# A change to a kernel

A Trainium2 kernel in raw Bass. Each change is traced through the code before it is run; then its result is given, and at the end why.

## The inputs

From the reference program:

~~~python
D_MODEL = 1024
BATCH = 1
SEQ = 512
DEPTH = 2
GRID_W = 64
CTX_LEN = 256
CONV_DIM = 512
CONV_K = 31
ML_HEADS = 4
ML_HEAD_DIM = 128
ML_DIM = ML_HEADS * ML_HEAD_DIM
ML_CHUNK = 128
MLA_HEADS = 8
QK_NOPE = 64
QK_ROPE = 32
V_HEAD = 64
Q_LORA = 768
KV_LORA = 256
ROPE_THETA = 10000.0
ROPE_FREQ = QK_ROPE // 4
MLA_SCALE = (QK_NOPE + QK_ROPE) ** -0.5
Q_BLOCK = 128
D_FF = 4 * D_MODEL
N_BRANCH = 3
LN_EPS = 1e-5
COLS = (2 * CONV_DIM, 3 * ML_DIM, ML_DIM, 4 * ML_HEADS, Q_LORA, KV_LORA, QK_ROPE, N_BRANCH * D_MODEL)
IN_SPLITS = tuple(int(s) for s in np.cumsum(COLS)[:-1])
N_IN = int(sum(COLS))
OFF_GIF = COLS[0] + COLS[1] + COLS[2]
DEPTH_2 = 1
PLE_DIM = 256
D_MIX = D_MODEL
W_GRP = D_MIX // 4
N_HEADS_GRP = 4
HEAD_DIM = W_GRP // N_HEADS_GRP
GMLP_CHUNK = 128
RGLRU_CONV = 4
RGLRU_C = 8.0
HGRN_CHUNK = 64
POOL_WINDOWS = (2, 4, 8, 16)
D_FF_2 = 2816
FFN_CONV = 3
EPS = 1e-6
COLS_A = 2 * W_GRP
COLS_B = 2 * W_GRP
COLS_C = 4 * W_GRP
COLS_D = W_GRP
OFF_B = COLS_A
def setup_inputs(seed=0):
    out = dict(first_inputs(seed))
    for name, value in second_inputs(seed + 1).items():
        if name != "x":
            out[name + "_2"] = value
    return out
def setup_inputs(seed=0):
    import zlib
    import numpy as np
    out = dict(_drawn_inputs(seed))
    spreads = {}
    factors = {'ctx': 6.951,
     'c_ctx': 6.052,
     'b_mod': 5.621,
     'b_dw': 8.0,
     'conv_norm_g': 8.0,
     'conv_norm_b': 8.0,
     'mlstm_norm_g': 8.0,
     'q_norm_g': 8.0,
     'w_uq': 8.0,
     'kv_norm_g': 8.0,
     'w_ukv': 3.712,
     'w_mla_out': 3.668,
     'b_out': 8.0,
     'b1': 8.0,
     'b2': 8.0,
     'norm1_g_2': 3.866,
     'a_ln_g_2': 128.163,
     'a_ln_b_2': 125.559,
     'b_ba_2': 154.335,
     'b_bx_2': 58.915,
     'c_norm_g_2': 86.627,
     'norm2_g_2': 13.272,
     'ffn_conv_b_2': 13.236,
     'norm3_g_2': 200.0,
     'final_g_2': 24.188,
     'a_bs_2': 17.13,
     'b_conv_b_2': 20.849,
     'd_scale_2': 13.355,
     'p_2': 8.0,
     'w_pe_2': 8.0,
     'w_pg_2': 8.0}
    for name, (base, spread) in spreads.items():
        noise = np.random.default_rng([zlib.crc32(name.encode()), seed]).standard_normal(out[name].shape)
        drawn = base * np.exp(spread * noise) if base else spread * noise
        out[name] = jnp.asarray(drawn.astype(out[name].dtype))
    for name, factor in factors.items():
        out[name] = (out[name] * factor).astype(out[name].dtype)
    return out
~~~

## The kernel

This version passes the check below. Parts that the changes do not touch are left out, as marked.

~~~python
from contextlib import ExitStack
import numpy as np
import concourse.bass as bass
from concourse import mybir
F32 = mybir.dt.float32
F32R = mybir.dt.float32r
I32 = mybir.dt.int32
ALU = mybir.AluOpType
ACT = mybir.ActivationFunctionType
AX = mybir.AxisListType
P = 128
D = 1024
KT = D // P
TX, TC = 512, 256
T = TX + TC
NTX, NT = TX // P, T // P
# ... lines 17 to 22 left out
MLA_HEADS, NOPE, ROPE, VH = 8, 64, 32, 64
PAIRS = MLA_HEADS // 2
# ... lines 25 to 30 left out
BIG = 1e30
OFF_CONV, OFF_QKV, OFF_O, OFF_GIF = 0, 1024, 2560, 3072
OFF_CQ, OFF_CKV, OFF_KR, OFF_GATES = 3088, 3856, 4112, 4144
SLOTS = 4
# ... lines 35 to 41 stand in the diff
class Signal:
    def __init__(self, sem):
        self.sem, self.before = sem, 0
    def at(self, k):
        return self.before + k
    def passed(self, k):
        self.before += k
class Run:
    def __init__(self, name, first, groups, loads, body, split, split_first, looped, kts=None):
        self.kts = kts or [KT] * body
        self.name, self.first, self.groups, self.loads, self.body = name, first, groups, loads, body
        self.looped = looped
        self.split, self.split_first = split, split_first
        self.split_total = sum(split[g % body] for g in range(groups))
# ... lines 56 to 61 left out
def constants():
    ident = np.eye(P, dtype=np.float32)
    s, t = np.arange(P)[:, None], np.arange(P)[None, :]
    late = np.where(s > t, np.float32(BIG), np.float32(0))
    halves = (s // HD2 == t // HD2).astype(np.float32)
    misc = np.zeros((P, 4 * P + 4), np.float32)
    rope = np.zeros((P, 2 * TX + P), np.float32)
# ... lines 69 to 86 left out
    base = np.concatenate([ident, late, halves, misc], 1)
# ... lines 88 to 125 left out
    last = [(n, rows(v), 0) for n, v in one.items()]
# ... lines 127 to 140 left out
    runs, core.runs = [], {}
    def add(name, groups, loads, body=4, split=True, looped=True, kts=None):
        before = runs[-1] if runs else None
        run = Run(name, before.first + before.groups if runs else 0, groups, loads, body,
                  [split] * body if isinstance(split, bool) else split,
                  before.split_first + before.split_total if runs else 0,
                  looped and groups // body >= 3 and split in (True, False), kts)
        runs.append(run)
        core.runs[name] = run
# ... lines 150 to 176 left out
                return block(tiled(a["w_mod"][layer]), g * P)(slot)
# ... lines 178 to 205 left out
    core.run_list = runs
    core.n_groups = runs[-1].first + runs[-1].groups
def load_weights(core, sp, upto):
    for run in core.run_list:
# ... lines 210 to 213 left out
        def load(i, q, n_of_i):
            slot = (run.first + q) % SLOTS
            n = run.first + q + n_of_i
            sources = run.loads(core.ring[:, slot, :], i, q)
            if not isinstance(n, int) or n >= SLOTS:
                sp.wait_ge(core.weights_used.sem, n - SLOTS + 1)
            for dst, src in sources[:2]:
                sp.dma_start(dst, src).then_inc(core.weights_landed[slot], 16)
            for dst, src in sources[2:]:
                sp.dma_start(dst, src).then_inc(core.rope_weights.sem, 16)
# ... lines 224 to 227 left out
        bodies = (hi - j) // body
# ... lines 229 to 236 left out
    core.loaded = max(core.loaded, min(upto, core.n_groups))
def prefetch(core, sp, *names):
    last = core.runs[names[-1]]
# ... lines 240 to 251 left out
    at = order.index(q) - LEAD
    if isinstance(i, int) and i == 0 and at < 0:
        split = [r.first + g for r in core.run_list for g in range(r.groups) if r.split[g % r.body]]
        at = split.index(run.first + q) - LEAD
# ... lines 256 to 268 left out
    for r, run in enumerate(runs):
# ... lines 270 to 288 left out
def bodies(eng, n, before=0):
    for i in range(before):
        yield i, False
    if n > before + 1:
        with eng.Fori(before, n - 1) as i:
            yield i, False
    yield n - 1, True
def ahead(core, act, run, i, q, last):
    order = [x for x in range(run.body) if run.split[x]]
    at = order.index(q) + LEAD
# ... lines 299 to 310 left out
def gemm(core, f, width=T):
    return bank(core, 2 * f, width)
def product(core, pe, run, i, q, use, f, high, low, kts=KT, width=T, first=True, last=True, m=P, ready=None, cuts=None, between=None, late=0, ks=None, done=True):
# ... lines 314 to 325 left out
        for a, b, at in cuts:
# ... lines 327 to 330 left out
        for a, b, at in cuts:
# ... lines 332 to 346 left out
def paired_products(core, pe, run, q, use, f, high, low, ready, width=T, cuts=None, between=None):
# ... lines 348 to 350 left out
    weights = [[w[:, split_slot(run, q + g), :].rearrange("p (k c) -> p k c", c=P) for w in (core.ring_high, core.ring_low)]
               for g in range(2)]
    def with_high(g, k):
        for a, b, at in cuts:
# ... lines 355 to 358 left out
        for a, b, at in cuts:
# ... lines 360 to 376 left out
        if between is not None and k in between:
# ... lines 378 to 391 left out
def view(core, at, n, width=T):
# ... lines 393 to 401 left out
HEADS_OUT = NT * 512 + 9 * NT * 4
# ... lines 403 to 412 left out
def col(core, name, k=0, n=1):
    return core.vec[:, core.cols[name] + k:core.cols[name] + k + n]
POOL_SHARE, ACT_SHARE = 4, 7
class FirstModulation:
    def __init__(self, core, a, near):
        self.core, self.w = core, tiled(a["w_mod"][0])
        far = core.arena[:, len(core.row_tiles) * P:len(core.row_tiles) * P + 2 * KT * 4 * P].rearrange(
            "p (m k j c) -> p m k j c", m=2, k=KT, j=2)
        self.blocks = [(near, far)[m // 2][:, m % 2] for m in range(4)]
        self.in_rows = [bank(core, 5 + kind, P) for kind in range(2)]
        self.sums = bank(core, 7, 32)
        self.rows = core.arena[:, 9472:9472 + 8 * P].rearrange("p (n c) -> p n c", c=P)
        self.loaded = [core.flag(f"first_mod_loaded{m}") for m in range(4)]
        self.made, self.copied, self.turned, self.ready = (core.flag("first_mod_" + n) for n in (
            "rows_made", "rows_copied", "rows_turned", "ready"))
    def load(self, sp, m):
        for kind in range(2):
            at = kind * D + 2 * m * P
            sp.dma_start(self.blocks[m][:, :, kind, :], self.w[:, :, at:at + 2 * P]).then_inc(self.loaded[m].sem, 16)
# ... lines 432 to 451 left out
        v, mod = self.core.nc.vector, self.core.mod[0]
# ... lines 453 to 464 left out
    def passed(self):
        for flag in self.loaded:
            flag.passed(32)
        for flag, k in ((self.made, 8), (self.copied, 8), (self.turned, 4), (self.ready, 8)):
            flag.passed(k)
# ... lines 470 to 483 left out
    first = core.first = FirstModulation(core, a, near)
    in_first = 6 * P
    def turn_of(n):
        at = (4 + 2 * (n % 2)) * 512
        return core.ps[:, at:at + D]
    def vector_turn(n):
        at = n * P if n < 6 else 1024 + (n - 6) * P
# ... lines 491 to 518 left out
        sp.dma_start(core.base, a["base"]).then_inc(base_in.sem, 16)
# ... lines 520 to 579 left out
    for flag in tokens_in:
        flag.passed(16)
    for flag, k in ((turned, NT), (token_copied, 2 * NT), (vectors_turned, 1), (vectors_copied, 2),
                    (pool_loaded, 16 * n_vec(0, POOL_SHARE)), (act_loaded, 16 * n_vec(POOL_SHARE, ACT_SHARE)),
                    (sp_loaded, 16 * n_vec(ACT_SHARE, len(tiles)))):
        flag.passed(k)
def mod_rows_pair(core, pe, run, i, q, rows):
    weights = [core.ring[:, landed(core, pe, run, i, q + g), :].rearrange("p (k c) -> p k c", c=P) for g in range(2)]
    for half in range(KT // 2):
        for j in range(COND_TILES):
            k = 2 * half + j % 2
            mm = pe.matmul(rows[j * COND_ROWS:(j + 1) * COND_ROWS], core.cond[:, k, :], weights[j // 2][:, k, :], start=(half == 0),
                           stop=(half == KT // 2 - 1))
            if half == KT // 2 - 1 and j % 2:
                mm.then_inc(core.weights_used.sem, 1)
# ... lines 595 to 598 left out
def mod_finish(core, dve, l, lo, hi, sums):
    added, mod = core.flag("mod_added"), core.mod[l]
    n, count = hi - lo, 1
    core.nc.vector.tensor_tensor(mod[:, lo:hi, :], sums.rearrange("p (f j) -> p f j", j=2),
                                 col(core, f"b_mod{l}", lo, n).unsqueeze(2).to_broadcast([P, n, 2]), ALU.add).then_inc(added.sem, 1)
    dve.wait_ge(added.sem, added.at(1))
    for at in (8, 32):
        if lo <= at < hi:
            core.nc.vector.tensor_scalar(mod[:, at:at + 8, :], mod[:, at:at + 8, :], 1.0, None, ALU.add).then_inc(added.sem, 1)
            count += 1
    added.passed(count)
POOL_TILES = (1, 3, 5)
class Features:
    def __init__(self, core, high, low):
        self.core, self.high, self.low = core, high, low
        self.made, self.high_made, self.ready = core.flag("features_made"), core.flag("features_high_made"), core.flag("features_ready")
        self.pool_ready = core.flag("features_ready_from_pool")
# ... lines 616 to 640 left out
    def passed(self, n, from_pool=0):
        self.made.passed(n)
        self.high_made.passed(n)
        self.ready.passed(n - from_pool)
        self.pool_ready.passed(from_pool)
# ... lines 646 to 648 left out
        mod = self.core.mod[l]
# ... lines 650 to 689 left out
    def passed(self):
        self.made.passed(KT - len(self.act_tiles))
        self.made_by_act.passed(len(self.act_tiles))
        self.high_made.passed(KT)
        self.ready.passed(KT)
# ... lines 695 to 706 left out
    def __init__(self, core):
        base = core.gates
        self.maximum, self.mrow = base[:, 0:T], base[:, T:T + 32]
        self.colv = base[:, T + 32:T + 224].rearrange("p (d k c h) -> p d k c h", d=2, k=4, c=NT)
        self.decay = base[:, T + 224:T + 272].rearrange("p (d h c) -> p d h c", d=2, h=4)
        self.rd, self.both = [slice(0, 4), slice(32, 36)], slice(0, 36)
GATES = T + 272
def project_stage(core, l, seam=None):
    nc, both = core.nc, l == 0
    wx = T if both else TX
    runs = {n: core.runs[f"{n}{l}"] for n in ("conv", "cq", "ckv", "small", "o", "qkv")}
# ... lines 718 to 731 left out
    conv = conv_view(core)
# ... lines 733 to 840 left out
            act.wait_ge(used.sem, group_done(core, *group("conv", 2 * q)))
# ... lines 842 to 951 left out
            dve.wait_ge(used.sem, group_done(core, *group("conv", 2 * q + 1)))
# ... lines 953 to 1071 left out
    for flag, k in ((squared, 8), (half_summed, 1), (spread_summed, 1), (spread_copied, 2), (totals_ready, 1), (logged, 2), (rstd_step, 10),
                    (scaled, 8), (cleared, 2), (gate_step, 4), (log_ready, 1), (rows_turned, 1), (row_step, core.gate_rows),
                    (args_ready, 8), (row_exp, 4), (cols_turned, 1)):
# ... lines 1075 to 1077 left out
class SquareSum:
    def __init__(self, core, dve, tmp):
        self.nc, self.dve, self.tmp, self.total, self.step = core.nc, dve, tmp, core.square_sum, core.flag("square_step")
        self.nc.vector.memset(self.total, 0.0).then_inc(self.step.sem, 1)
    def add(self, x, n, before=0):
# ... lines 1083 to 1086 left out
class TokenScale:
    def __init__(self, core, rstd, half, squares, count=D, name="token"):
        self.core, self.rstd, self.half, self.squares, self.count = core, rstd, half, squares, count
        self.summed, self.logged, self.step = (core.flag(f"{name}_{n}") for n in ("summed", "logged", "step"))
# ... lines 1091 to 1093 left out
        pe.matmul(self.squares, self.core.ones, self.core.square_sum, start=True, stop=True).then_inc(self.summed.sem, 1)
# ... lines 1095 to 1109 left out
    def passed(self):
        self.summed.passed(1)
        self.logged.passed(1)
        self.step.passed(5)
def attention_stage(core, l):
    nc, both = core.nc, l == 0
    run = core.runs[f"heads{l}"]
# ... lines 1117 to 1123 left out
    at = NT * MLA_HEADS * VH
# ... lines 1125 to 1138 left out
        "v_copied", "v_copied_by_act", "rounded", "rough_scored", "max_ready", "rows_turned", "rows_copied", "odd_rows_copied", "scored", "exp_ready",
        "added", "attended", "totaled", "result_copied", "totals_copied", "inverted", "divided")}
# ... lines 1141 to 1147 stand in the diff
    conv_total, conv_norm = gemm(core, 3, wz), {n: core.flag("at_conv_" + n) for n in (
# ... lines 1149 to 1152 left out
    place = {"kr": 2, "qr0": 0, "qr1": 1, "qn0": 2, "perm0": 0, "perm1": 1, "qn1": 0, "qn2": 1, "qn3": 2, "k0": 3, "k1": 2, "k2": 3,
# ... lines 1154 to 1156 left out
    def at_group(kind, n):
        g = HEAD_GROUPS[l].index((kind, n))
        return g // 4, g % 4
    def projected(eng, name):
        if name in last_use:
            eng.wait_ge(core.weights_used.sem, group_done(core, run, *at_group(*last_use[name])))
# ... lines 1163 to 1165 left out
    steps_of = [(p, i) for p in range(PAIRS) for i in range(items)]
# ... lines 1167 to 1170 left out
    def unit_at(p, i, j):
# ... lines 1172 to 1180 stand in the diff
    inverse_at_last = {0: [(0, 0)], 1: [(0, 1)], 2: [(1, 0)]} if both else {0: [(0, 0)], 1: [(0, 1)]}
# ... lines 1182 to 1187 left out
    def _(pe):
        def weights(kind, n):
# ... lines 1190 to 1196 left out
        def turn_mods(b):
            pe.wait_ge(mod_copied.sem, mod_copied.at(b + 1))
            return turn_mod_rows(core, pe, lambda pair: mod_rows, 1, mod_sums[:, 4 * b:4 * b + 4])
# ... lines 1200 to 1319 left out
        def total(p, ctx):
# ... lines 1321 to 1325 left out
            for j in range(2):
                source, to = (ctx_sums[j], last_totals if last_ctx else totals[:, 0:TC]) if ctx else (sums[j], totals)
# ... lines 1328 to 1353 left out
        for g, (p, i) in enumerate(steps_of):
            first, second = unit_at(p, i, 0), unit_at(p, i, 1)
# ... lines 1356 to 1367 left out
            if g in mod_steps:
# ... lines 1369 to 1373 left out
                mod_rows_pair(core, pe, run, *at_group("mod", 2 * b), mod_in)
# ... lines 1375 to 1384 stand in the diff
            projected(act, f"qr{r}")
# ... lines 1386 to 1489 left out
    def _(dve):
# ... lines 1491 to 1534 left out
        def close_attended(p):
            n = closings * p + closings
            to, width, lo, source = (recip_ctx, TC, TX, ctx_result) if both else (recip, TX, 0, result)
# ... lines 1538 to 1547 left out
        def invert_last(ctx, which):
# ... lines 1549 to 1553 left out
            to, source = (recip_ctx, last_totals) if ctx else (recip, totals)
            nc.vector.reciprocal(to[:, a:b], source[:, a:b]).then_inc(s["inverted"].sem, 1)
        def divide_last(ctx):
            p = PAIRS - 1
            dve.wait_ge(s["inverted"].sem, s["inverted"].at(inverses * p + 2 + ctx))
            by, width, lo, source = (recip_ctx, TC, TX, ctx_result) if ctx else (recip, TX, 0, result)
            nc.vector.tensor_tensor(out[:, p, lo:lo + width], source, by, ALU.mult).then_inc(s["divided"].sem, 1)
        def copy_mods(b):
            dve.wait_ge(core.weights_used.sem, group_done(core, run, *at_group("mod", 2 * b + 1)))
            nc.vector.tensor_copy(mod_rows, mod_in).then_inc(mod_copied.sem, 1)
# ... lines 1564 to 1605 left out
        for g, (p, i) in enumerate(steps_of):
            if i == items - 1 and p + 1 < PAIRS:
                row_copy(p + 1, 0)
            first, second = unit_at(p, i, 0), unit_at(p, i, 1)
# ... lines 1610 to 1623 left out
                row_copy(p, 1)
            for ctx, which in (inverse_at if p + 1 < PAIRS else inverse_at_last).get(i, []) if p else []:
# ... lines 1626 to 1647 stand in the diff
                    ("rope_step", 4), ("q_rotated", 2), ("even_copied", 8), ("odd_copied", 8), ("v_copied", 3), ("v_copied_by_act", 3),
                    ("one_ready", 2), ("rounded", 4 * PAIRS), ("rough_scored", PAIRS * len(units)), ("max_ready", PAIRS * len(units)),
                    ("rows_turned", row_sets * PAIRS), ("rows_copied", row_sets * PAIRS), ("odd_rows_copied", row_sets * PAIRS), ("scored", 2 * len(steps_of)),
# ... lines 1651 to 1654 left out
def mlstm_stage(core, l, hidden):
    nc, both = core.nc, l == 0
# ... lines 1657 to 1664 left out
    at = R_CQ
# ... lines 1666 to 1676 left out
    at = R_GIF - 2 * 532
# ... lines 1678 to 1682 left out
    ident, late = core.picks[:, 0, :], core.picks[:, 1, :]
    corner = [(ident, late), (late, ident)]
    steps = [(d, CHUNK_ORDER[d][j], both or CHUNK_ORDER[d][j] < NTX) for j in range(NT) for d in range(2)]
    n_steps = len(steps)
# ... lines 1687 to 1695 left out
    assert not any(fresh[n] for n in by_dve)
# ... lines 1697 to 1884 left out
    def _(dve):
        for i, source in enumerate((core.ident, core.late)):
            nc.vector.tensor_copy(core.picks[:, i, :], source).then_inc(s["picks_ready"].sem, 1)
# ... lines 1888 to 1929 left out
    def divide_late(dve, j):
# ... lines 1931 to 1934 left out
        for h in range(4):
            nc.vector.scalar_tensor_tensor(hs[:, c, h, :], num[k % 2][:, h, 0:P], den[k % 2][:, 8 + h:9 + h], hs[:, c, h, :],
# ... lines 1937 to 1942 stand in the diff
        self.core, self.l, self.s, self.hs, self.mean_var, self.shift, self.sigo = core, l, s, hs, mean_var, shift, sigo
        self.mla, self.mla_out, self.ntk, self.n_outs, self.n_steps, self.n_added = mla, mla_out, ntk, n_outs, n_steps, n_added
        self.of_act, self.late_moments, self.turns = of_act, late_moments, (0, 1, 3, 2)
        self.last_denominator, self.divide_late = last_denominator, divide_late
        self.copied = core.flag("ml_attention_copied")
# ... lines 1948 to 1951 left out
    def late_banks_free(self, pe):
        s, no = self.s, self.n_outs
        pe.wait_ge(s["num_ready"].sem, s["num_ready"].at(no))
        pe.wait_ge(s["state_ready"].sem, s["state_ready"].at(4 * (self.n_steps - 2)))
# ... lines 1956 to 1967 left out
    def free_branch(self, act, k):
        s = self.s
        if k == 0:
            act.wait_ge(self.copied.sem, self.copied.at(4))
            act.wait_ge(s["state_ready"].sem, s["state_ready"].at(4 * (self.n_steps - 2)))
# ... lines 1973 to 1999 left out
    def turn(self, pe, use):
        s, free = self.s, self.core.tile_free
        for i, h in enumerate(self.turns):
            done, k = (s["scaled_by_act"], self.of_act.index(h)) if h in self.of_act else (s["scaled"], (0, 3).index(h))
            pe.wait_ge(done.sem, done.at(self.ntk * (k + 1)))
# ... lines 2005 to 2010 left out
            mm.then_inc(s["h_turned"].sem, 1)
    def gate(self, dve):
        s, w = self.s, self.ntk * P
        for i, h in enumerate(self.turns):
            dve.wait_ge(s["h_turned"].sem, s["h_turned"].at(i + 1))
            self.core.nc.vector.scalar_tensor_tensor(self.sigo[:, h, 0:w], gemm(self.core, i % 2, w), col(self.core, f"ml_g{self.l}", h),
                                                     self.sigo[:, h, 0:w], ALU.mult, ALU.mult).then_inc(s["h_gated"].sem, 1)
    def passed(self):
        s, no, ntk, n_steps = self.s, self.n_outs, self.ntk, self.n_steps
        self.copied.passed(4)
        for name, k in (("k_turned", NT), ("k_copied", NT), ("cleared", 3), ("v_turned", 4), ("v_copied", 4), ("picks_ready", 3),
                        ("maxima_ready", 4), ("scored", no), ("decay_ready", 4 * no), ("p_ready", no), ("kw_ready", n_steps - 2),
                        ("products", n_steps), ("attended", no), ("inter_scaled", 4 * no), ("num_ready", no),
                        ("state_ready", 4 * (n_steps - 2)), ("den_step", 3 * no), ("out_added", self.n_added), ("last_added", 8), ("counted", 4 * ntk),
# ... lines 2025 to 2031 stand in the diff
    branches = [{"mla": view(core, A_MLA, 4), "conv": conv_view(core), "mlstm": view(core, A_SIGO, 4)}[n] for n, _, _ in BRANCHES]
    merged = view(core, 0, KT)
    sig, prod = view(core, A_VA, 2), view(core, A_VA + 2 * T, 2)
    y_high, y_low = core.y.operands()
    high_made, split_made = core.flag("branch_high_made"), core.flag("branch_split_made")
# ... lines 2037 to 2040 left out
    norm = core.head_norm
    h_gated = norm.s["h_gated"]
# ... lines 2043 to 2048 stand in the diff
        low_parts(core, pool, *runs, made=LEAD)
    @block.tensor
    def _(pe):
# ... lines 2052 to 2054 left out
        for b, run in enumerate(runs):
# ... lines 2056 to 2060 left out
            def branch_ready(k):
                pe.wait_ge(split_made.sem, split_made.at(4 * b + k + 1))
# ... lines 2063 to 2073 left out
    def _(act):
# ... lines 2075 to 2078 left out
        for b, run in enumerate(runs):
# ... lines 2080 to 2082 left out
            for k in range(4):
                if b == 0:
                    norm.free_branch(act, k)
# ... lines 2086 to 2091 stand in the diff
                    act.wait_ge(used.sem, group_done(core, run, i, f))
                    act.wait_ge(multiplied.sem, multiplied.at(8 * b + f + 1) + 2 * i)
                    at = core.cols[f"b_gates{l}"] + 8 * BRANCHES[b][1] + f
                    act.activation(sig[:, f, 0:w], gemm(core, f, w), ACT.Sigmoid,
                                   bias=core.vec[:, bass.ds(i * 2 + at, 1)]).then_inc(gated.sem, 1)
# ... lines 2097 to 2102 left out
        def round_merged(k):
            act.wait_ge(merged_step.sem, merged_step.at(8 + k + 1))
            act.activation(core.u.high[:, k, 0:w], merged[:, k, 0:w], ACT.Copy).then_inc(merged_high.sem, 1)
# ... lines 2106 to 2115 left out
    def _(dve):
# ... lines 2117 to 2126 left out
        for b, run in enumerate(runs):
            for k in range(4):
                if b == 0 and k == 1:
                    norm.divide_late(dve, 1)
# ... lines 2131 to 2137 stand in the diff
                        for k in range(3 * f, 3 * f + 3):
# ... lines 2139 to 2151 stand in the diff
                norm.gate(dve)
            else:
# ... lines 2154 to 2159 stand in the diff
    high_made.passed(12)
    split_made.passed(12)
# ... lines 2162 to 2168 left out
def scale_residual(core, act, l, g, bias, spans, after=None):
    ready = core.flag("gated_bias_ready")
    act.wait_ge(ready.sem, ready.at(1))
    for k in range(KT):
        if after is not None:
            after(k)
        for j, (a, b) in enumerate(spans):
# ... lines 2176 to 2184 stand in the diff
    x_ready()
# ... lines 2186 to 2191 left out
class Seam:
    def __init__(self, core, l, following, ranges, tiles, cols, gains, spans, first_gain, first_bias):
        self.core, self.nc, self.l, self.following, self.ranges = core, core.nc, l, following, ranges
# ... lines 2195 to 2199 left out
        self.gain, self.bias = (gains[:, j * n:(j + 1) * n].rearrange("p (k j) -> p k j", j=spans) for j in range(2))
# ... lines 2201 to 2217 left out
        at = 5 * 512 + TC if j == 2 else 7 * 512 + 8 * j
        return self.core.ps[:, at + t:at + t + n]
    def col(self, j, h):
        t = self.tokens[h]
        return self.cols[:, 8 * j + t[0]:8 * j + t[0] + len(t)]
# ... lines 2223 to 2308 left out
        at = 1 + 8 * h
# ... lines 2310 to 2339 left out
        act.activation(self.col(4, h), self.col(2, h), ACT.Sqrt, bias=self.core.eps[:, 0:1]).then_inc(self.s["root"].sem, 1)
    def evict_late(self, dve):
        run, (a, b) = self.core.runs[f"mlp{self.l}"], self.ranges[1]
# ... lines 2343 to 2370 left out
        gain, bias = self.scalars(k, 0)
# ... lines 2372 to 2374 left out
            .then_inc(self.s["made"].sem, 1)
# ... lines 2376 to 2393 left out
    def make(self, dve, h, tiles, last=False):
        for k in tiles:
            self.scale(dve, h, k)
            if k + 4 - h < KT:
                self.center(dve, h, k + 4 - h)
            if h == 0 and k in self.by_dve:
                self.make_by_dve(dve, k)
            if k:
                self.low(dve, h, k - 1)
        if last:
            self.low(dve, h, KT - 1)
# ... lines 2405 to 2417 left out
    def finish(self, act, k):
        for h, (a, b) in enumerate(self.ranges):
            if h == 0 and k in self.by_dve:
                self.wait(act, "made", self.by_dve.index(k) + 1)
            x = self.core.x[:, k, a:b]
            ins = act.activation(x, x, ACT.Identity, scale=col(self.core, f"ln2_g{self.l}", k), bias=col(self.core, f"ln2_b{self.l}", k))
        ins.then_inc(self.s["x_made"].sem, 1)
    def passed(self):
        n = len(self.ranges)
        for name, k in (("half_done", 2 * (n - 1)), ("shift_summed", 1), ("total", 5 + n), ("y_made", 6 + 2 * n), ("squared", 6 + 2 * n),
                        ("square_step", 5 + n), ("evicted_late", 2 * (n - 1)), ("summed", n), ("cols_summed", n), ("squares_summed", n),
                        ("chain", 1 + 8 * n), ("root", n), ("spread", n), ("centered", KT * n), ("scaled", KT * n), ("high", KT * n),
                        ("made", len(self.by_dve)), ("made_by_act", KT * n - len(self.by_dve)), ("ready", KT * n),
                        ("weight_low", n - 1), ("gains", 2 if self.first_bias is None else 3), ("x_made", KT)):
            self.s[name].passed(k)
class GateRates:
    def __init__(self, core):
        self.core, self.nc = core, core.nc
        self.step, self.exped, self.count = core.flag("gate_rate_step"), core.flag("gate_rate_exped"), 0
        self.lb, self.oml, self.lt = (core.small[:, 2 * n:2 * n + 2] for n in range(3))
        self.rate, self.neg = core.small[:, 48:50], core.small[:, 50:52]
        self.e, self.z, self.z2, self.series = (core.small[:, 52 + 2 * n:54 + 2 * n] for n in range(4))
        self.lam, self.c_lb = col(core, "b_lam", 0, 2), col(core, "c_lb", 0, 2)
# ... lines 2441 to 2473 left out
    def __init__(self, core, seam, rstd, cols):
        self.core, self.nc, self.seam, self.rstd = core, core.nc, seam, rstd
        self.mean, self.half, self.first, self.exact = (cols[:, 4 * n:4 * n + 4] for n in range(4))
        self.sums, self.wide = seam.col_sum(2, 0, NTX), bank(core, 7, TX)
        self.s = {n: core.flag("ts_" + n) for n in ("squared", "added", "summed", "root", "step", "spread", "rstd")}
# ... lines 2479 to 2527 left out
    def passed(self):
        for name, k in (("squared", KT), ("added", KT - 1), ("summed", 1), ("root", 1), ("step", 6), ("spread", 1), ("rstd", 1)):
            self.s[name].passed(k)
SEAM = 64
SUMS_AFTER = (4, 5)
def out_mlp_stage(core, l, seam):
# ... lines 2534 to 2637 left out
    def _(act):
        scale_residual(core, act, l, 2, f"b_out{l}", spans)
        act.wait_ge(s["gain_step"].sem, s["gain_step"].at(3))
        for n, source in enumerate((gain, bias)):
            act.activation(u.high[:, :, w + n * ns:w + (n + 1) * ns], source, ACT.Copy).then_inc(s["gain_step"].sem, 1)
# ... lines 2643 to 2668 left out
        act.activation(mean[:, 0:w], gemm(core, 2, w), ACT.Copy, scale=1.0 / D).then_inc(s["mean_ready"].sem, 1)
# ... lines 2670 to 2684 left out
        for i, last in bodies(act, quarters, 1):
# ... lines 2686 to 2698 left out
            for q in range(KT):
# ... lines 2700 to 2705 left out
                columns = seam.ranges[0] if q >= KT - 2 else (0, w)
# ... lines 2707 to 2713 left out
                    act.activation(core.eps[:, 3:4], core.eps[:, 0:1], ACT.Sqrt)
# ... lines 2715 to 2721 stand in the diff
        norm_gain, norm_bias = (col(core, f"ln1_{n}{l}", 0, KT).unsqueeze(2).to_broadcast([P, KT, ns]) for n in "gb")
        mod = core.mod[l]
        nc.vector.tensor_tensor(gain, mod[:, 32:40, 0:ns], norm_gain, ALU.mult).then_inc(step.sem, 1)
        nc.vector.tensor_tensor(bias, mod[:, 32:40, 0:ns], norm_bias, ALU.mult).then_inc(step.sem, 1)
        dve.wait_ge(step.sem, step.at(2))
        nc.vector.tensor_tensor(bias, bias, mod[:, 24:32, 0:ns], ALU.add).then_inc(step.sem, 1)
# ... lines 2728 to 2751 left out
        for k in range(KT):
# ... lines 2753 to 2764 left out
            if 0 < k < KT - 1:
                for t in made(k - 1):
                    add_square(t)
                for t in made(k):
# ... lines 2769 to 2775 stand in the diff
        dve.wait_ge(ready.sem, ready.at(2))
        nc.vector.scalar_tensor_tensor(res_bias, norm_bias, ALPHA, core.gated_bias[:, :, 0:ns], ALU.mult, ALU.add).then_inc(step.sem, 1)
        step = s["var_step"]
        dve.wait_ge(s["summed"].sem, s["summed"].at(1))
        nc.vector.scalar_tensor_tensor(half[:, 0:w], gemm(core, 2, w), 1.0 / D, shift[:, 0:w], ALU.mult, ALU.subtract).then_inc(step.sem, 1)
# ... lines 2781 to 2784 left out
        nc.vector.scalar_tensor_tensor(var[:, 0:w], gemm(core, 3, w), 1.0 / D, half[:, 0:w], ALU.mult, ALU.subtract).then_inc(step.sem, 1)
# ... lines 2786 to 2789 left out
        def evict(i, q):
            cols, to = cols_of[own(i, q)], pre_of[own(i, q)]
            dve.wait_ge(used.sem, group_done(core, run, i, q))
            nc.vector.tensor_scalar(cols[:, 0:ns], extra(q % 2)[:, 0:ns], -1.0, None, ALU.mult).then_inc(s["cols_made"].sem, 1)
# ... lines 2794 to 2814 left out
        for i, last in bodies(dve, quarters, 1):
# ... lines 2816 to 2829 left out
            for q in range(KT):
# ... lines 2831 to 2852 left out
                add_branch(q, 40, lambda: dve.wait_ge(free[q % 2].sem, free[q % 2].at(4 + 4 + q // 2 + 1) + 8 * i), 1 if split_here else ns)
# ... lines 2854 to 2871 left out
LEVELS = 7
# ... lines 2873 to 3804 left out
def build(nc, a, out):
    core = Core()
    core.nc = nc
    with ExitStack() as ctx:
        def sb(name, shape):
            return ctx.enter_context(nc.sbuf_tensor(name, shape, F32))
# ... lines 3811 to 3817 left out
        done = []
# ... lines 3819 to 3824 left out
        core.ring_high, core.ring_low = (ctx.enter_context(nc.sbuf_tensor(f"weights_{part}", [P, LEAD, SLOT], F32R))
# ... lines 3826 to 3828 left out
        def space(stack, name, n, side="left"):
            return stack.enter_context(nc.sbuf_tensor(name, [P, n], F32, side=side))[:, :]
        def features(stack, name, n, width, kind=Features, side="left"):
            return kind(core, *(stack.enter_context(nc.sbuf_tensor(f"{name}_{part}", [P, n, width], F32R, side=side))[:, :, :]
# ... lines 3833 to 3863 left out
        with ExitStack() as layers:
# ... lines 3865 to 3875 left out
            for l in range(DEPTH):
                w, late = (T, TX) if l == 0 else (TX, TX)
                with ExitStack() as branches:
                    core.conv = space(branches, f"conv{l}", ARENA - A_CONV)
                    with ExitStack() as outer:
# ... lines 3881 to 3891 left out
                        core.picks = outer.enter_context(nc.sbuf_tensor(f"triangles{l}", [P, 2, P], F32R))[:, :, :]
                        attention_stage(core, l)
                        next_block()
                        core.retire([n for n in signals if n.startswith(("at_", "first_mod_", "tokens_", "vectors_"))])
# ... lines 3896 to 3904 stand in the diff
                    core.seam = space(inner, f"seam{l}", SEAM)
                    core.u = features(inner, f"mlp_u{l}", KT, T + 4)
# ... lines 3907 to 3924 left out
_INS = [
# ... lines 3926 to 3931 left out
def kernel(**inputs):
# ... lines 3933 to 3935 left out
    from concourse.bass_utils import run_bass_kernel_spmd as _run
# ... lines 3937 to 3943 stand in the diff
    out = nc.dram_tensor("out", (1, TX, D), F32, kind="ExternalOutput").ap()
    build(nc, aps, out)
    return _run(nc, [arrays], core_ids=[0]).results[0]["out"]
~~~

## The check

Each version is built for the chip and then run in the instruction-level simulator with its race detector on. The run must end, and the outputs must be finite and agree with the reference within bounds. A version can fail by a data race, a semaphore race, a deadlock, NaN or inf, wrong values, a read of memory that it has not written, or a refusal by the build. The simulator fills memory that was never written with NaN and refuses most reads of bytes that still belong to an earlier tile. The race detector takes semaphore waits and drains, with what follows from them, as order. Queue order serves between TensorE's matmuls and transposes, except in the row-tile case below; on another engine it does not order a compute instruction's write after an earlier compute instruction's read, whatever the distance. It also counts as data races, when nothing orders them, two engines on one PSUM bank and 32-partition quadrant, reads included; two matmuls from different row tiles of one tiling mode into one bank and quadrant; and two Pool instructions in which different Q7 cores both read or both write the same 16 partitions, the cores being counted from each operand's start partition. A wait on an engine's compute instruction covers its earlier compute instructions. Most reads of SBUF or PSUM bytes last written under another tensor's name are refused, padding included.

## Change 1, to the kernel above

~~~diff
--- before.py
+++ after.py
@@ -35,7 +35,9 @@
 GROUP = P
 SLOT = KT * GROUP
 MOD_FIRST = 16
-MOD_HEAD = [[(0, n) for n in range(MOD_FIRST, 48)] + [(1, n) for n in range(MOD_FIRST)], [(1, n) for n in range(MOD_FIRST, 48)]]
+MOD_HEAD = [[(1, n) for n in range(MOD_FIRST)], []]
+MOD_PLACES = 4
+MOD_AT = {1: [(1, 2), (2, 3), (2, 3), (2, 3)], 2: [(2, 3), (2, 3), (2, 2), (0, 0)]}
 LEAD = 2
 BRANCHES = [("mla", 2, "w_mla_out"), ("conv", 0, "w_conv_out"), ("mlstm", 1, "w_mlstm_out")]
 COND_TILES, COND_ROWS = 4, 32
@@ -1141,7 +1143,7 @@
     rough, scores, result, totals = gemm(core, 0), [bank(core, 2 + j, TX) for j in range(2)], bank(core, 4, TX), bank(core, 5, TX)
     ctx_result, rows, mod_bank = core.ps[:, TX + TC:2 * TX], bank(core, 6, TX), bank(core, 7, 512)
     n_mods = len(MOD_HEAD[l])
-    mod_in, mod_sums = mod_bank[:, 0:P], mod_bank[:, 512 - 2 * n_mods:]
+    mod_in, mod_sums = mod_bank[:, 0:P], mod_bank[:, 512 - 2 * MOD_FIRST:]
     mod_copied, mod_turned = core.flag("modulation_rows_copied"), core.flag("modulation_turned")
     z, wz = conv_view(core), wq
     squares, partial, mean, half = keys_of[0:4], keys_of[0], keys_of[0], keys_of[1]
@@ -1172,9 +1174,8 @@
         return units_of.get(i, (None, None))[j] if p + 1 < PAIRS else None
     def adds_until(p, i, j):
         return p * adds_of_pair + 2 * (max(i, 1) - 1) + j + 1
-    usual, at_last, after = ((0, 1, 2, 3, 4, 5), (0, 1, 2, 3, 6), 1) if both else ((1, 2, 3, 4), (1, 2), 2)
-    mod_steps = [g for g, (p, i) in enumerate(steps_of) if i in (usual if p + 1 < PAIRS else at_last)]
-    n_steps = len(mod_steps) + after
+    mod_steps = [g for g, (p, i) in enumerate(steps_of) if both and i in (2, 4)]
+    n_steps = len(mod_steps)
     assert 2 * n_steps == n_mods
     halves = [(0, TC), (TC, TX)]
     inverse_at = {0: [(0, 0)], 2: [(0, 1)], 4: [(1, 0)]} if both else {0: [(0, 0)], 5: [(0, 1)]}
@@ -1375,10 +1376,8 @@
             if i == 0 and both:
                 turn_rows(p, 1)
         attend(len(steps_of) - 1)
-        for b in range(len(mod_steps), n_steps):
-            turn_mods(b - 1)
-            mod_rows_pair(core, pe, run, *at_group("mod", 2 * b), mod_in)
-        turn_mods(n_steps - 1).then_inc(mod_turned.sem, 1)
+        if both:
+            turn_mods(n_steps - 1).then_inc(mod_turned.sem, 1)
     @block.scalar
     def _(act):
         def raw_queries(r):
@@ -1626,22 +1625,19 @@
                 invert(p - 1, ctx, which)
         if not both:
             invert_last(0, 0)
-            copy_mods(n_steps - 2)
         invert_last(0, 1)
         divide_last(0)
-        copy_mods(n_steps - 1)
         if both:
             invert_last(1, 0)
             divide_last(1)
-        dve.wait_ge(mod_turned.sem, mod_turned.at(1))
-        mod_finish(core, dve, l, MOD_FIRST, 48, mod_sums[:, 0:2 * (48 - MOD_FIRST)])
-        if both:
-            mod_finish(core, dve, l + 1, 0, MOD_FIRST, mod_sums[:, 2 * (48 - MOD_FIRST):])
+            dve.wait_ge(mod_turned.sem, mod_turned.at(1))
+            mod_finish(core, dve, l + 1, 0, MOD_FIRST, mod_sums)
     for name, k in (("spread_summed", 2), ("copied", 2), ("totals_ready", 2), ("centered", 4), ("squared", 4), ("logged", 1), ("step", 5),
                     ("scaled", 4)):
         c[name].passed(k)
-    mod_copied.passed(n_steps)
-    mod_turned.passed(1)
+    if both:
+        mod_copied.passed(n_steps)
+        mod_turned.passed(1)
     core.rope_loaded.passed(16)
     core.rope_weights.passed(64)
     for name, k in (("projected", len(steps)), ("kr_step", 2), ("kr_rotated", 1), ("kr_copied", MLA_HEADS), ("raw_copied", 2),
@@ -1937,6 +1933,73 @@
                                            ALU.mult, ALU.add).then_inc(s["last_added"].sem, 1)
     core.head_norm = HeadNorm(core, l, s, hs, mean_var, shift, sigo, mla, mla_out, ntk, len(outs), n_steps, pool_steps[outs[-1]],
                               heads_of_act, lambda dve: moments(dve, stat_late), lambda dve: denominator(dve, n_steps - 1), divide_late)
+class LateModulation:
+    def __init__(self, core, l, a, heads_out):
+        self.core, self.l, self.n = core, l, 2 if l == 0 else 1
+        self.sources = [a["c"], a["c_ctx"].rearrange("(o n) -> o n", o=1)][:self.n]
+        self.weights = a["w_mod_columns"][l].rearrange("(g p) k -> g p k", p=P)
+        self.groups = range(MOD_FIRST, 48)
+        self.cond = heads_out[:, 0:2 * D].rearrange("p (j k) -> p j k", k=D)
+        self.out = heads_out[:, 2 * D:3 * D]
+        self.places = [core.conv[:, i * D:(i + 1) * D] for i in range(MOD_PLACES)]
+        self.landed = [core.flag(f"late_mod_landed{i}") for i in range(MOD_PLACES)]
+        self.cond_landed, self.opened, self.cond_made, self.made = (core.flag("late_mod_" + n) for n in (
+            "conditions_landed", "conditions_opened", "conditions_made", "made"))
+        self.until, done = {}, 0
+        for b in (1, 2):
+            for i in range(4):
+                for f in range(2):
+                    self.until[b, i, f] = done, min(done + MOD_AT[b][i][f], len(self.groups))
+                    done = self.until[b, i, f][1]
+        assert done == len(self.groups)
+        self.sent = 0
+    def load_conditions(self, sp, h_turned):
+        sp.wait_ge(h_turned.sem, h_turned.at(4))
+        for j, source in enumerate(self.sources):
+            sp.dma_start(self.cond[:, j, :], source.to_broadcast([P, D])).then_inc(self.cond_landed.sem, 16)
+    def load(self, sp, upto, split_made):
+        for m in range(self.sent, min(upto, len(self.groups))):
+            if m == 0:
+                sp.wait_ge(split_made.sem, split_made.at(8))
+            elif m == MOD_PLACES - self.n:
+                sp.wait_ge(self.cond_made.sem, self.cond_made.at(self.n))
+            if m >= MOD_PLACES:
+                sp.wait_ge(self.made.sem, self.made.at(self.n * (m - MOD_PLACES + 1)))
+            sp.dma_start(self.places[m % MOD_PLACES], self.weights[self.groups[m]]).then_inc(self.landed[m % MOD_PLACES].sem, 16)
+        self.sent = max(self.sent, min(upto, len(self.groups)))
+    def open_conditions(self, act, split_made):
+        act.wait_ge(self.cond_landed.sem, self.cond_landed.at(16 * self.n))
+        act.wait_ge(split_made.sem, split_made.at(8))
+        for j in range(self.n):
+            act.activation(self.places[MOD_PLACES - 1 - j], self.cond[:, j, :], ACT.Sigmoid).then_inc(self.opened.sem, 1)
+    def make_conditions(self, dve):
+        for j in range(self.n):
+            dve.wait_ge(self.opened.sem, self.opened.at(j + 1))
+            self.core.nc.vector.tensor_tensor(self.cond[:, j, :], self.cond[:, j, :], self.places[MOD_PLACES - 1 - j], ALU.mult)\
+                .then_inc(self.cond_made.sem, 1)
+    def make(self, dve, b, i, f):
+        first, last = self.until[b, i, f]
+        for m in range(first, last):
+            place, g = m % MOD_PLACES, self.groups[m]
+            dve.wait_ge(self.landed[place].sem, self.landed[place].at(16 * (m // MOD_PLACES + 1)))
+            if m == 0:
+                dve.wait_ge(self.cond_made.sem, self.cond_made.at(self.n))
+            for j in range(self.n):
+                out = self.places[place] if j == self.n - 1 else self.out
+                if out is self.out and m:
+                    dve.wait_ge(self.made.sem, self.made.at(self.n * (m - 1) + 1))
+                self.core.nc.vector.tensor_tensor_reduce(out, self.places[place], self.cond[:, j, :], 1.0,
+                                                         col(self.core, f"b_mod{self.l}", g), ALU.mult, ALU.add,
+                                                         self.core.mod[self.l][:, g, j:j + 1]).then_inc(self.made.sem, 1)
+    def finish(self, dve):
+        mod, done = self.core.mod[self.l], self.n * len(self.groups)
+        dve.wait_ge(self.made.sem, self.made.at(done))
+        self.core.nc.vector.tensor_scalar(mod[:, 32:40, 0:self.n], mod[:, 32:40, 0:self.n], 1.0, None, ALU.add).then_inc(self.made.sem, 1)
+        dve.wait_ge(self.made.sem, self.made.at(done + 1))
+        for i, flag in enumerate(self.landed):
+            flag.passed(16 * len(self.groups[i::MOD_PLACES]))
+        for flag, k in ((self.cond_landed, 16 * self.n), (self.opened, self.n), (self.cond_made, self.n), (self.made, done + 1)):
+            flag.passed(k)
 class HeadNorm:
     def __init__(self, core, l, s, hs, mean_var, shift, sigo, mla, mla_out, ntk, n_outs, n_steps, n_added, of_act, late_moments,
                  last_denominator, divide_late):
@@ -2025,7 +2088,7 @@
                         ("averaged", 4 * ntk), ("root_ready", 1), ("std_ready", 1), ("shifted", 1), ("scaled", 2 * ntk),
                         ("scaled_by_act", 2 * ntk), ("h_turned", 4), ("h_gated", 4)):
             s[name].passed(k)
-def merge_stage(core, l):
+def merge_stage(core, l, late):
     nc, both = core.nc, l == 0
     w = T if both else TX
     runs = [core.runs[f"{n} branch{l}"] for n, _, _ in BRANCHES]
@@ -2043,6 +2106,16 @@
     block = core.block
     @block.sync
     def _(sp):
+        for b, run in enumerate(runs):
+            for i in range(4):
+                load_weights(core, sp, run.first + 4 * i + 4)
+                if b and i:
+                    late.load(sp, late.until[b, i - 1, 0][1] + MOD_PLACES, split_made)
+                elif b == 2:
+                    late.load(sp, late.until[1, 3, 0][1] + MOD_PLACES, split_made)
+                elif b:
+                    late.load_conditions(sp, norm.s["h_turned"])
+                    late.load(sp, MOD_PLACES, split_made)
         prefetch(core, sp, *(r.name for r in runs))
     @block.gpsimd
     def _(pool):
@@ -2086,6 +2159,8 @@
                 act.activation(core.y.high[:, k, 0:w], branches[b][:, k, 0:w], ACT.Copy).then_inc(high_made.sem, 1)
                 if b == 0 and k == 1:
                     act.activation(core.eps[:, 3:4], core.eps[:, 0:1], ACT.Sigmoid)
+            if b == 1:
+                late.open_conditions(act, split_made)
             for i, last in bodies(act, 4, 1 if b == 0 else 0):
                 for f in range(2):
                     ahead(core, act, run, i, f, last)
@@ -2131,7 +2206,9 @@
                 dve.wait_ge(high_made.sem, high_made.at(4 * b + k + 1))
                 nc.vector.tensor_tensor(core.y.low[:, k, 0:w], branches[b][:, k, 0:w], core.y.high[:, k, 0:w].bitcast(F32),
                                         ALU.subtract).then_inc(split_made.sem, 1)
-            for i, last in bodies(dve, 4, 1 if b == 0 else 0):
+            if b == 1:
+                late.make_conditions(dve)
+            for i, last in bodies(dve, 4, 1) if b == 0 else [(i, i == 3) for i in range(4)]:
                 for f in range(2):
                     n = 8 * b + f
                     if last and b == 2:
@@ -2139,13 +2216,14 @@
                             split_merged(k)
                     dve.wait_ge(used.sem, group_done(core, run, i, 2 + f))
                     dve.wait_ge(gated.sem, gated.at(n + 1) + 2 * i)
-                    m = merged[:, i * 2 + f, 0:w] if last else merged[:, bass.ds(i * 2 + f, 1), 0:w].rearrange("p f t -> p (f t)")
+                    m = merged[:, i * 2 + f, 0:w] if isinstance(i, int) else merged[:, bass.ds(i * 2 + f, 1), 0:w].rearrange("p f t -> p (f t)")
                     dst = m if b == 0 else prod[:, f, 0:w]
                     nc.vector.tensor_tensor(dst, gemm(core, 2 + f, w), sig[:, f, 0:w], ALU.mult).then_inc(multiplied.sem, 1)
                     dve.wait_ge(multiplied.sem, multiplied.at(n + 3) + 2 * i)
                     dve.sem_inc(free[2 + f].sem, 1)
                     if b:
                         nc.vector.tensor_tensor(m, m, prod[:, f, 0:w], ALU.add).then_inc(merged_step.sem, 1)
+                        late.make(dve, b, i, f)
                 if b == 0 and isinstance(i, int) and i == 0:
                     norm.scale(dve)
             if b == 0:
@@ -2154,6 +2232,7 @@
                 dve.wait_ge(merged_step.sem, merged_step.at(8 * b))
         for k in range(6, KT):
             split_merged(k)
+        late.finish(dve)
     core.u.passed()
     norm.passed()
     merged_high.passed(KT)
@@ -2176,9 +2255,9 @@
             ins = act.activation(core.x[:, k, a:b], core.x[:, k, a:b], ACT.Identity, scale=ALPHA, bias=core.gated_bias[:, k, j:j + 1])
             if j == len(spans) - 1:
                 ins.then_inc(core.flag("residual_scaled").sem, 1)
-def gate_bias(core, dve, l, g, bias):
-    core.nc.vector.tensor_tensor(core.gated_bias, core.mod[l][:, 8 * g:8 * g + 8, :],
-                                 col(core, bias, 0, KT).unsqueeze(2).to_broadcast([P, KT, 2]),
+def gate_bias(core, dve, l, g, bias, n):
+    core.nc.vector.tensor_tensor(core.gated_bias[:, :, 0:n], core.mod[l][:, 8 * g:8 * g + 8, 0:n],
+                                 col(core, bias, 0, KT).unsqueeze(2).to_broadcast([P, KT, n]),
                                  ALU.mult).then_inc(core.flag("gated_bias_ready").sem, 1)
 def add_total(core, dve, k, w, x_ready, before=0):
     step = core.flag("total_step")
@@ -2715,7 +2794,7 @@
         seam.root(act, 0)
     @block.vector
     def _(dve):
-        gate_bias(core, dve, l, 2, f"b_out{l}")
+        gate_bias(core, dve, l, 2, f"b_out{l}", ns)
         if not both:
             core.gate_rates.begin(dve)
         step = s["gain_step"]
@@ -2769,7 +2848,8 @@
                     center(t)
         add_square(KT - 2)
         add_square(KT - 1)
-        nc.vector.tensor_tensor(core.gated_bias, mod[:, 40:48, :], col(core, f"b2{l}", 0, KT).unsqueeze(2).to_broadcast([P, KT, 2]),
+        nc.vector.tensor_tensor(core.gated_bias[:, :, 0:ns], mod[:, 40:48, 0:ns],
+                                col(core, f"b2{l}", 0, KT).unsqueeze(2).to_broadcast([P, KT, ns]),
                                 ALU.mult).then_inc(core.flag("gated_bias_ready").sem, 1)
         nc.vector.tensor_scalar(res_gain, col(core, f"ln1_g{l}", 0, KT), ALPHA, None, ALU.mult).then_inc(step.sem, 1)
         ready = core.flag("gated_bias_ready")
@@ -3896,9 +3976,9 @@
                         core.hidden = core.u = Modulated(core, *shared)
                         mlstm_stage(core, l, core.hidden)
                     with ExitStack() as inner:
-                        space(inner, f"heads_out{l}", HEADS_OUT)
+                        heads_out = space(inner, f"heads_out{l}", HEADS_OUT)
                         core.y = features(inner, f"branch{l}", 4, T)
-                        merge_stage(core, l)
+                        merge_stage(core, l, LateModulation(core, l, a, heads_out))
                         core.retire([n for n in signals if n.startswith("ml_")])
                 core.total = core.arena[:, A_VA:A_VA + T]
                 with ExitStack() as inner:
@@ -3937,7 +4017,8 @@
     nc = _bacc.Bacc("TRN2", target_bir_lowering=False, num_devices=1, dynamic_dma_scratch_size=8192)
     arrays, aps = {}, {}
     base, rope, second = constants()
-    for name, value in [(n, inputs[n]) for n in _INS] + [("base", base), ("rope", rope), ("second", second)]:
+    columns = _np.swapaxes(_np.asarray(inputs["w_mod"]), 1, 2)
+    for name, value in [(n, inputs[n]) for n in _INS] + [("w_mod_columns", columns), ("base", base), ("rope", rope), ("second", second)]:
         value = _np.ascontiguousarray(value)
         arrays[f"in_{name}"] = value
         aps[name] = nc.dram_tensor(f"in_{name}", value.shape, _mybir.dt.from_np(value.dtype), kind="ExternalInput").ap()
~~~

### Trace

1. Hunks in order.
- `MOD_HEAD` becomes 16 groups of layer 1 for l=0 and none for l=1; `MOD_PLACES` and `MOD_AT` are new.
- `mod_sums` becomes the last 32 columns of bank 7.
- `mod_steps` becomes i in (2,4), l=0 only.
- The PE tail and DVE tail lose their extra modulation steps; `mod_copied` and `mod_turned` are passed only for l=0.
- New class `LateModulation`: buffers in `heads_out` and `core.conv`, flags `late_mod_*`.
- `merge_stage` interleaves its loads on SP, its sigmoids on ACT, its products on DVE; the DVE loop is unrolled for b=1,2.
- `gate_bias` and the b2 product are narrowed to `ns` columns.
- `build` passes `heads_out`; `kernel` adds `w_mod_columns`.

2. Attention counts. For l=0, four pairs times i=2,4 give `n_steps` = 8, and 2*8 = 16 = `n_mods`. For l=1, both are 0. `turn_mods(b)` writes `mod_sums[:, 4*b:4*b+4]`, ending at column 32; `mod_finish(core, dve, l + 1, 0, MOD_FIRST, mod_sums)` reads 16*2 columns. The old tail copied exactly the `after` steps past `mod_steps`, so the loop copies every step of `mod_steps`, and the last turn after `attend` waits for copy 8. The loop's copy line is left out, but the old counts leave no other reading. Closed.

3. Do the group totals still fit bodies of four? Layer 0 drops from 48 to 16 modulation groups and layer 1 from 32 to 0, 32 fewer each. The generator of `HEAD_GROUPS` is left out; the multiple of four is kept.

4. Coverage of columns 16..47. `until` runs: b=1 gives (0,1),(1,3),(3,5),(5,8),(8,10),(10,13),(13,15),(15,18); b=2 gives (18,20),(20,23),(23,25),(25,28),(28,30),(30,32), then empty twice. The total is 32, so the assert holds. `finish` adds 1.0 to columns 32:40, replacing the addition that `mod_finish` made. For l=1 only column 0 is written, and the narrowed printed readers take `0:ns`. Closed by those slices.

5. Who owns the memory? `cond` takes floats 0:2048 and `out` 2048:3072 of `heads_out`, whose size is 3072+216 = 3288. The condition DMA waits `h_turned.at(4)`, the last transpose of the heads. `places` takes 4*1024 floats of `core.conv`, of size `ARENA - A_CONV`; both constants are left out. Loads into places wait `split_made.at(8)`, and that split follows `high_made`, so both readers of the conv branch are done. The scratch places 2 and 3 (l=0) hold sigmoids until `cond_made.at(2)`; load m=2 waits for exactly that. Writes precede reads under the same tensor names.

6. Could SP deadlock? At (1,0) it issues the first four weights of run 1, then the conditions, then m=0..3. ACT opens the conditions before its body, DVE multiplies them before its body, so m=2 is released. At (1,1) upto = 1+4 = 5: m=4 waits for m=0, made at DVE (1,0,0), already loaded.
Middle trip: DVE (1,2,0) needs m=8 and 9. SP (1,2) loads through 5+4 = 9, that is m≤8. m=9 comes at SP (1,3), after the weights of body 3, which need PE to finish body 2. PE's banks for body 2 were freed by `free` in body 1, and within body 2 `dve.sem_inc(free[2 + f].sem, 1)` precedes `late.make`. So PE finishes, m=9 waits only for m=5, and the load goes out.
Last: SP (2,3) loads m=29..31, waiting for 25..27, made at (2,1,1). No cycle in the printed lines.

7. Now the products. `made` counts, l=0, n=2: the j=0 instruction of m is number 2m+1, j=1 is 2m+2. The wait before j=0 for m>0 is `made.at(2(m-1)+1)`, the earlier write to `self.out`: the write-after-write on the junk output is covered. Load m+4 waits `made.at(2(m+1))`, so reuse by DMA is covered too.

8. What orders the two products of one m? `out = self.places[place] if j == self.n - 1 else self.out`. At m=0:
- j=0: reads places[0] and cond 0, writes `self.out`, increments `made` to 1.
- j=1: reads places[0] and cond 1, writes `out` = places[0], increments `made` to 2.
So j=1 overwrites all 1024 columns that j=0 has just read: a write after an earlier read. The only wait in the inner loop is guarded by `if out is self.out and m`, false for j=1. The waits on `landed` and `cond_made` stand before the j loop. Nothing between the two waits for `made.at(1)`.

9. Does something else order them? Both are VectorE instructions, and the check says queue order there does not order a write after an earlier read, whatever the distance. The Trainium skill (VectorE page) likewise says that the drain between Vector instructions is a start-to-start gap and no data-visibility fence; its accumulator rule does not supply a semaphore wait. The same pair recurs: m=9 uses place 1, j=0 being number 19 and j=1 number 20, with no wait for 19; m=31 uses place 3, numbers 63 and 64, likewise. The neighbouring code keeps such waits: `multiplied` is waited after each multiply, which covers the preceding add's read of `prod` before that buffer is rewritten. For l=1, n=1 leaves one in-place instruction per m and no pair.

10. Remaining places. The landed counts 16*(m//4+1) are per place, each next load following the made wait, so no increments mix. Merged indices i*2+f run 0..7. Operands are SBUF fp32 on VectorE. `finish` waits made 64, then 65. These hold.

11. Forecast. The one definite fault is step 8: for l=0, j=1 writes the place that j=0 reads, on the same Vector queue with no wait, 32 times on every schedule. The values would probably come out right, but the detector should report a data race first. The unseen size of `core.conv` is only a possible earlier refusal.

Verdict before the run: it fails with a data race (chance of passing: 9 in 100).

### Result

The version passed the check. It also gave the right result on a Trainium2 chip.

## Why change 1 passed

A near version failed with a data race:

~~~text
RaceCondition: Single-core race (core 0)
WRITE(heads_out0) without proper synchronization with prior op WRITE(heads_out0) which is DVE instruction #774, but this WRITE is only synchronized with DVE instructions through #772.
[cut]
~~~

From that version to this one:

~~~diff
--- before.py
+++ after.py
@@ -1986,5 +1986,8 @@
                 dve.wait_ge(self.cond_made.sem, self.cond_made.at(self.n))
             for j in range(self.n):
-                self.core.nc.vector.tensor_tensor_reduce(self.out, self.places[place], self.cond[:, j, :], 1.0,
+                out = self.places[place] if j == self.n - 1 else self.out
+                if out is self.out and m:
+                    dve.wait_ge(self.made.sem, self.made.at(self.n * (m - 1) + 1))
+                self.core.nc.vector.tensor_tensor_reduce(out, self.places[place], self.cond[:, j, :], 1.0,
                                                          col(self.core, f"b_mod{self.l}", g), ALU.mult, ALU.add,
                                                          self.core.mod[self.l][:, g, j:j + 1]).then_inc(self.made.sem, 1)
~~~

The riskiest place is the full-width output of `tensor_tensor_reduce`, of which only the accumulated column in `mod` is wanted. The near version sent it to `self.out`, a slice of `heads_out`, in every trip. With `self.n` = 2 (layer 0), trips j=0 and j=1 of one m wrote the same bytes with no wait between them. The message reports this as two unsynchronized writes to `heads_out0`, the prior one DVE #774; likely the m=0 pair, since the message does not name the trips.

Now j=1 writes its own `self.places[place]`, so only j=0 writes `self.out`. For m>0 it first waits for `self.made.at(self.n * (m - 1) + 1)`: 1 at m=1, 61 at m=31, each the previous write of `self.out`. Reloads wait for `self.made.at(self.n * (m - MOD_PLACES + 1))`, which is 2 at m=4, after both products.

j=1 overwrites a place that j=0 has read, with no wait. The passing run shows that the detector accepts this pair; nothing printed says why. Likely it counts because j=1 reads the same bytes itself, in place. The chip run was right; the Trainium skill calls VectorE a strict FIFO.

The deciding rule comes from the message: VectorE queue order does not order two writes.

The trace in hindsight. Step 8 found the pair correctly: `out = self.places[place] if j == self.n - 1 else self.out` makes j=1 overwrite what j=0 reads. Step 9 then went wrong by applying the check's sentence on a write after an earlier read literally. It treated j=1 as a plain overwriter without asking whether an instruction that reads and writes the same operand is judged alike. The printed call shows `self.places[place]` as both input and `out`, which deserved that question and a much smaller certainty. Taken literally, the sentence disagrees with the passing run, and the run does not settle the mechanism.

Step 9 also used the skill's drain warning against the pair. That warning concerns a read after a write; here the order at stake is a write after a read.

Step 7 had closed the true risk, the repeated write of `self.out`, with the right wait values. The recounts in steps 4, 6 and 8 hold, as do the numbers 19, 20, 63 and 64.

To carry over. When several VectorE instructions share one discarded output buffer, check that each write waits for the previous write of it. Judge an in-place instruction that follows a read of the same operand separately from one that overwrites bytes it does not read.
